# A change to a kernel

A Trainium2 kernel in raw Bass. Each change is traced through the code before it is run; then its result is given, and at the end why.

## The inputs

From the reference program:

~~~python
D_MODEL = 1024
BATCH = 1
SEQ = 256
DEPTH = 1
NORM_EPS = 1e-6
L2_EPS = 1e-6
ROPE_THETA = 500000.0
NEG_INF = -1e30
GDN_HEADS = 8
GDN_DK = 128
GDN_DV = 128
GDN_CONV = 4
GDN_CHUNK = 64
NSA_HEADS = 8
NSA_GROUPS = 2
NSA_REP = NSA_HEADS // NSA_GROUPS
NSA_DK = 128
NSA_DV = 128
ROT_DIM = NSA_DK // 4
CMP_LEN = 32
CMP_STRIDE = 16
SEL_LEN = 64
SEL_TOPK = 16
WINDOW = 512
Q_BLOCK = 128
SEL_FORCE = 1e4
MEM_LEN = 256
XATTN_HEADS = 4
XATTN_DH = 128
N_EXPERTS = 32
TOP_K = 4
D_EXPERT = D_MODEL
SWIGLU_LIMIT = 7.0
SWIGLU_ALPHA = 1.702
MOE_BLOCK = 256
IN_WIDTHS = (
    GDN_HEADS * GDN_DK,
    GDN_HEADS * GDN_DK,
    GDN_HEADS * GDN_DV,
    GDN_HEADS * GDN_DV,
    GDN_HEADS,
    GDN_HEADS,
    NSA_HEADS * NSA_DK,
    NSA_GROUPS * NSA_DK,
    NSA_GROUPS * NSA_DV,
    NSA_GROUPS * NSA_DK,
    NSA_GROUPS * NSA_DV,
    NSA_GROUPS * NSA_DK,
    NSA_GROUPS * NSA_DV,
    NSA_HEADS * 3,
    D_MODEL,
    D_MODEL,
)
D_IN = sum(IN_WIDTHS)
~~~

The reference program's inputs, by name, type and shape:

~~~text
x: float32 [1, 256, 1024]
mem: float32 [1, 256, 1024]
attn_norm_g: float32 [1, 1024]
w_in: float32 [1, 1024, 8744]
gdn_conv_w: float32 [1, 4, 3072]
gdn_a_log: float32 [1, 8]
gdn_dt_bias: float32 [1, 8]
gdn_norm_g: float32 [1, 128]
cmp_pe_k: float32 [1, 32, 128]
cmp_w1_k: float32 [1, 4096, 128]
cmp_w2_k: float32 [1, 128, 128]
cmp_pe_v: float32 [1, 32, 128]
cmp_w1_v: float32 [1, 4096, 128]
cmp_w2_v: float32 [1, 128, 128]
w_branch_a: float32 [1, 1024, 1024]
w_branch_b: float32 [1, 1024, 1024]
w_mix_out: float32 [1, 1024, 1024]
xattn_norm_g: float32 [1, 1024]
mem_norm_g: float32 [1, 1024]
xattn_w_q: float32 [1, 1024, 512]
xattn_w_kv: float32 [1, 1024, 1024]
xattn_w_o: float32 [1, 512, 1024]
ffn_norm_g: float32 [1, 1024]
router_w: float32 [1, 1024, 32]
router_b: float32 [1, 32]
w_gate_up: float32 [1, 32, 1024, 2048]
b_gate_up: float32 [1, 32, 2048]
w_down: float32 [1, 32, 1024, 1024]
b_down: float32 [1, 32, 1024]
final_norm_g: float32 [1024]
~~~

## The kernel

This version passes the check below. Parts that the changes do not touch are left out, as marked.

~~~python
import math
import numpy as np
import concourse.bass as bass
from concourse import mybir
from contextlib import ExitStack
P = 128
D = 1024
KT = D // P
SEQ = 256
TT = SEQ // P
HEADS = 8
GROUPS = 2
REP = HEADS // GROUPS
DH = 128
CONV = 4
ROT = 32
CMP_LEN, CMP_STRIDE = 32, 16
NCMP = (SEQ - CMP_LEN) // CMP_STRIDE + 1
XH = 4
NE = 32
TOPK = 4
# ... lines 22 to 29 left out
C_KC = C_NQ + D
KV = GROUPS * DH
C_VC, C_KS, C_VS, C_KW, C_VW = (C_KC + KV * i for i in range(1, 6))
C_NG = C_KC + 6 * KV
C_MA = C_NG + 3 * HEADS
C_MB = C_MA + D
K_ID, K_TRIU, K_STRICT, K_ONES, K_ZERO, K_CAUSAL, K_IOTA, K_CMPA = (P * i for i in range(8))
K_CMPM = K_CMPA + TT * NCMP
K_E = K_CMPM + TT * NCMP
K_SEL = K_E + NE
K_EPS = K_SEL + NE
NK = K_EPS + 1
R_ROT, R_COS, R_SIN = 0, ROT, ROT + SEQ
NR = ROT + 2 * SEQ
SLOT = 256
RING = 4
# ... lines 46 to 76 left out
def build(nc, a, dbg=None):
    f32, bf16, i32 = mybir.dt.float32, mybir.dt.bfloat16, mybir.dt.int32
    ALU, ACT, AX = mybir.AluOpType, mybir.ActivationFunctionType, mybir.AxisListType
    def cols(w, c0, k=KT, n=SLOT):
        return w[:, c0:c0 + n].rearrange("(k p) n -> p k n", p=P)
    w_in = a["w_in"]
    chunks = [cols(w_in, c) for c in range(0, 4 * D, SLOT)]
    chunks += [cols(w_in, C_NQ + c) for c in range(0, D, SLOT)]
    chunks += [cols(w_in, c) for c in (C_KC, C_VC, C_KS, C_KW)]
    chunks += [cols(w_in, C_MA + c) for c in range(0, D, SLOT)]
# ... lines 87 to 99 stand in the diff
    chunks += [cols(a["w_branch_b"], c) for c in range(0, D, SLOT)]
    N_MIX = len(chunks)
    chunks += [cols(a["w_mix_out"], c) for c in range(0, D, SLOT)]
    N_XQ = len(chunks)
    chunks += [cols(a["xattn_w_q"], c) for c in range(0, XH * DH, SLOT)]
    N_XO = len(chunks)
# ... lines 106 to 112 stand in the diff
    start_goal = [first_goal[1] + 50 * b + 2 for b in range(HEADS // 2)]
# ... lines 114 to 120 stand in the diff
    step_goal = [[ct_goal[-1] + 9 * i + 5, ct_goal[-1] + 9 * i + 9] for i in range(8)]
    all_goal = PRODUCTS * len(fillers)
    ctx = ExitStack()
    with ctx:
# ... lines 125 to 143 left out
        X = sb("X", [P, TT, D])
        hT = sb("hT", [P, KT, SEQ])
        C = sb("C", [P, NK])
        R = sb("R", [ROT, NR])
        ring = sb("ring", [P, RING, KT * SLOT])
# ... lines 149 to 155 left out
        w_rt = sb("w_rt", [P, KT, NE])
        TK = sb("TK", [P, 4, TT, HEADS])
        gates = sb("gates", [P, TT, 3 * HEADS])
        stat = sb("stat", [P, 5, 3, TT])
# ... lines 160 to 169 left out
        rowsA, rowsB, memx, Xn = E(P), E(P), E(TT, D), E(TT, D)
        mT = E(KT, SEQ)
# ... lines 172 to 199 left out
        vtok = E(2, TT, KV)
        blk = E(2, CMP_LEN, GROUPS * NCMP)
        S = [E(REP, SEQ) for _ in range(2)]
# ... lines 203 to 207 left out
        s1, s1g = E(2, GROUPS * NCMP), E(2, GROUPS * NCMP)
# ... lines 209 to 212 left out
        yaT, mixT = big[:, 8:16, :], big[:, 16:24, :]
        def tiles(i, *dims):
            v = big[:, i:i + 8, :].rearrange("p a b -> p (a b)")
            return v.rearrange("p (a b) -> p a b", b=dims[-1]) if len(dims) == 2 else v.rearrange("p (a b c) -> p a b c", b=dims[1], c=dims[2])
        x2n = tiles(0, TT, D)
# ... lines 218 to 226 stand in the diff
        blk_ok w1_act w2_mm w2_ok qcopy rope_mm rope_ok
        sc_mm sc_read mx_ok ex_ok pn_ok tp_mm tp_taken cs_mm cs_max cs_exp cs_ok ct_mm ct_ok pv_mm pv_ok
        zsig z_ok mb_ok mixed
        lg_mm lg_sub lg_exp lg_ok rk_mm pass_ok prep_ok
# ... lines 231 to 233 left out
        ring_in = [sem(f"ring_in{i}") for i in range(RING)]
        gu_in = [sem(f"gu_in{k}") for k in range(KT)]
        dn_in = [sem(f"dn_in{k}") for k in range(KT)]
        psum = ctx.enter_context(nc.psum_tensor("psum", [P, 8 * 512], f32))
        PB = [psum[:, 512 * i:512 * (i + 1)] for i in range(8)]
# ... lines 239 to 241 left out
        ones = C[:, K_ONES:K_ONES + P]
        eps = C[:, K_EPS:K_EPS + 1]
        one = C[:, K_ONES:K_ONES + 1]
        def gain(n):
            return colsA[:, CONV * 24 + 8 * n:CONV * 24 + 8 * n + 8]
# ... lines 247 to 251 left out
        x3n = M(TT, D)
# ... lines 253 to 265 left out
        fgb = rflat[:, 0:D]
        bselv = bselb.bitcast(bf16)
        rb = small[0:1, 0:NE]
        mbf = mb[:, :, :].rearrange("p a b -> p (a b)")
        at["rt"] = 0
        def RT(*dims):
# ... lines 272 to 281 stand in the diff
        wd = early[:, KT * 2 * D:EXPERT].rearrange("p (k n) -> p k n", k=KT)
        def sparse_step(i):
            g, br, t = i // 4, i // 2 % 2, i % 2
            return dict(q=lambda h: qr[:, g * REP + h, t * P:(t + 1) * P], k=lambda h: big[:, 20 + 2 * br + g, :],
                        n=t + 1, S=S[i % 2], PT=PT[br], t=t, gate=gates[:, t, :].rearrange("p (h b) -> p h b", b=3)[:, g * REP:(g + 1) * REP, 1 + br:2 + br])
        def memory_step(t):
            return dict(q=lambda h: xqT[:, h, t * P:(t + 1) * P], k=lambda h: xkT[:, h, :], n=TT, S=S2[t], PT=PTx, t=t, gate=None)
        steps = [sparse_step(i) for i in range(8)] + [memory_step(t) for t in range(TT)]
        smx, ssum = small[:, 64:72].rearrange("p (a b) -> p a b", a=2), small[:, 72:80].rearrange("p (a b) -> p a b", a=2)
        scope = dict(locals())
# ... lines 292 to 298 stand in the diff
                if n >= RING:
                    sp.wait_ge(s["proj_done"], n - RING + 1)
                k = src.shape[1]
                dst = ring[:, n % RING, 0:k * src.shape[2]].rearrange("p (k n) -> p k n", k=k)
                sp.dma_start(dst, src).then_inc(ring_in[n % RING], 16)
# ... lines 304 to 310 stand in the diff
                    sp.dma_start(w_rt[:, :, :], a["router_w"].rearrange("(k p) n -> p k n", p=P)).then_inc(s["rt_in"], 16)
                    sp.dma_start(rb, a["router_b"]).then_inc(s["rt_in"], 16)
            sp.wait_ge(s["pv_ok"], 4)
            sp.wait_ge(s["prep_ok"], 1)
            sp.wait_ge(s["mixed"], 4)
            for k in range(KT):
                sp.dma_start(wg[:, k, :], a["w_gate_up"][0, k * P:(k + 1) * P, :]).then_inc(gu_in[k], 16)
            for k in range(KT):
                sp.dma_start(wd[:, k, :], a["w_down"][0, k * P:(k + 1) * P, :]).then_inc(dn_in[k], 16)
            sp.wait_ge(s["proj_done"], N_END)
            sp.dma_start(fgb, a["final_norm_g"].rearrange("(o d) -> o d", o=1).to_broadcast([P, D])).then_inc(s["fg_in"], 16)
            def expert(n, e):
                for k in range(KT):
                    sp.wait_ge(s["gu_used"], n * KT + (k + 1 - KT))
                    sp.dma_start(wg[:, k, :], a["w_gate_up"][bass.ds(e, 1), k * P:(k + 1) * P, :].rearrange("o p n -> (o p) n")).then_inc(gu_in[k], 16)
                for k in range(KT):
                    sp.wait_ge(s["dn_used"], n * KT + (k + 1 - KT))
                    sp.dma_start(wd[:, k, :], a["w_down"][bass.ds(e, 1), k * P:(k + 1) * P, :].rearrange("o p n -> (o p) n")).then_inc(dn_in[k], 16)
            with sp.Fori(1, NE) as e:
                expert(e, e)
            sp.wait_ge(s["pass_ok"], 1)
            many = sp.value_load(npass[0:1, 0:1], min_val=0, max_val=SEQ)
            with sp.If(many > CAP):
# ... lines 334 to 347 stand in the diff
                return pe.matmul(out, lhsT, rhs, start=start, stop=stop)
            def tr(out, in_):
# ... lines 350 to 361 stand in the diff
            tr(PB[0][:, 0:P], rowsA)
            tr(PB[0][:, P:P + 65], rowsB[0:65, :]).then_inc(s["cols_tr"], 1)
            norm_T(0)
            pe.wait_ge(s["wba_in"], 32)
            pe.wait_ge(s["hT_n"], 4)
# ... lines 367 to 372 left out
            last.then_inc(s["ba_mm"], 1)
            def chunk(slot, nth, turn, src, tok=False, tiles=2, half=None, kt=KT):
                bank = PB[slot % 2]
                if half in (None, 0):
                    pe.wait_ge(ring_in[slot], nth)
                    pe.wait_ge(s["proj_taken"], turn)
# ... lines 379 to 387 left out
                if half in (None, 1):
                    last.then_inc(s["proj_done"], 1)
            def chunk_n(n, src, **kw):
                chunk(n % RING, 16 * (n // RING + 1), n + 1, src, **kw)
# ... lines 392 to 395 left out
            pe.wait_ge(s["tp_ok"], 1)
            pe.wait_ge(s["hT_n"], 8)
# ... lines 398 to 400 left out
            last.then_inc(s["tp_tr"], 1)
            filled = [0]
            def fill(goal):
                goal = min(goal, all_goal)
                for j in range(filled[0], goal):
                    n, i, k = fillers[j // PRODUCTS], j // KT % 2, j % KT
                    if (i, k) == (0, 0):
                        pe.wait_ge(ring_in[n % RING], 16 * (n // RING + 1))
                        pe.wait_ge(s["proj_taken"], n + 1)
                        if n == N_BA:
                            pe.wait_ge(s["z_ok"], 1)
                    out = PB[n % 2][:, i * SEQ:(i + 1) * SEQ]
                    src = mT if N_XKV <= n < N_VS else oaT if n >= N_BA else hT
                    if N_XKV + 2 <= n < N_VS:
                        last = mm(out, src[:, k, i * P:(i + 1) * P], rw(n % RING)[:, k, :], k == 0, k == KT - 1)
                    else:
                        last = mm(out, rw(n % RING)[:, k, i * P:(i + 1) * P], src[:, k, :], k == 0, k == KT - 1)
                    if (i, k) == (1, KT - 1):
                        last.then_inc(s["proj_done"], 1)
                filled[0] = max(filled[0], goal)
# ... lines 421 to 451 left out
            def after(b, part):
# ... lines 453 to 483 left out
                else:
                    pe.wait_ge(s["sqo_ok"], b + 1)
                    mm(PB[7], ones, flat2(sqo)).then_inc(s["so_mm"], 1)
# ... lines 487 to 495 left out
            for b in range(HEADS // 2):
# ... lines 497 to 503 left out
                for lv in range(1, LEVELS):
# ... lines 505 to 520 left out
                    fill(gap_goal[b][2 * lv - 1])
            for part in range(5):
# ... lines 523 to 542 stand in the diff
            mm(PB[4][:, 0:GROUPS * NCMP], w2[:, 0, :], s1[:, 0, :])
            for g in range(GROUPS):
                last = mm(PB[4][0:NCMP, 64 + g * DH:64 + (g + 1) * DH], s1[:, 1, g * NCMP:(g + 1) * NCMP], w2[:, 1, :])
            last.then_inc(s["w2_mm"], 1)
            fill(w2_goal)
            pe.wait_ge(s["rope_in"], 16)
            for r in range(6):
                if r >= 2:
                    pe.wait_ge(s["rope_ok"], r - 1)
                src = big[0:ROT, 8 + 2 * r:10 + 2 * r, :] if r < 4 else big[0:ROT, 20 + 2 * (r - 4):22 + 2 * (r - 4), :]
                mm(PB[2 + r % 2][0:ROT, :], R[:, R_ROT:R_ROT + ROT], src.rearrange("p a b -> p (a b)")).then_inc(s["rope_mm"], 1)
# ... lines 554 to 593 left out
            for g in range(GROUPS):
# ... lines 595 to 602 left out
                for h in range(REP):
                    o = PB[6 + h // 2][:, (h % 2) * SEQ:(h % 2 + 1) * SEQ]
                    mm(o, vc[:, g, :], PcT[:, g * REP + h, :], True, False)
                    for br in range(2):
                        mm(o, vtok[:, br, 0, g * DH:(g + 1) * DH], PT[br][:, 0, h, :], False, False)
# ... lines 608 to 621 stand in the diff
            pe.wait_ge(s["proj_taken"], N_XO + 2)
            scores(8)
# ... lines 624 to 627 left out
            for h in range(XH):
                o = PB[h // 2][:, (h % 2) * SEQ:(h % 2 + 1) * SEQ]
                for kt in range(TT):
                    last = mm(o, xv[:, kt, h * DH:(h + 1) * DH], PTx[:, kt, h, :], kt == 0, kt == 1)
# ... lines 632 to 653 stand in the diff
                    for tt in range(TT):
                        last = mm(PB[4 + k // 4][:, (k % 4) * P:(k % 4 + 1) * P], x3n[:, tt, k * P:(k + 1) * P], Pg[:, tt, :, :].rearrange("p a b -> p (a b)"), tt == 0, tt == 1)
# ... lines 656 to 713 left out
                    experts(t)
        @block.scalar
# ... lines 716 to 734 stand in the diff
            act.preload_act_table_set("natural_log_exp_and_others")
            act.wait_ge(s["sp_lin"], 1)
            fn(g1[:, 2, :], g1[:, 1, :], ACT.Exp, scale=-1.0)
            fn(abias[:, 2:3], abias[:, 0:1], ACT.Exp)
            act.drain()
            fn(g1[:, 3, :], g1[:, 2, :], ACT.Ln, bias=one[0:HEADS, :]).then_inc(s["sp_exp"], 1)
            act.wait_ge(s["gc_ok"], 1)
            fn(TP[:, 2, :], g1[:, 0, :], ACT.Exp)
            fn(g1[:, 2, :], GB[:, 0, :], ACT.Exp).then_inc(s["gc_exp"], 1)
            for h in range(HEADS):
                act.dma_start(GBrow[:, h, :], GB[h:h + 1, :, :].rearrange("p a b -> p (a b)")).then_inc(s["gbrow_in"], 16)
            act.wait_ge(s["pads"], 1)
            act.preload_act_table(ACT.Sigmoid)
            with act.Fori(0, 3) as it:
                for j in range(RING):
                    act.wait_ge(s["proj_done"], 4 * it + (j + 1))
                    act.wait_ge(s["conv_ok"], 4 * it + (j + 1))
                    fn(raw[:, j % 2, :, CONV - 1:], PB[j % 2].rearrange("p (a b) -> p a b", b=SEQ)).then_inc(s["proj_taken"], 1)
                    act.wait_ge(s["conv_ok"], 4 * it + (j + 3))
                    fn(csg[:, j % 2, :], cy[:, j % 2, :], ACT.Sigmoid).then_inc(s["sig_ok"], 1)
# ... lines 755 to 761 stand in the diff
                    n = fillers[drained[0]]
                    act.wait_ge(s["proj_done"], n + 1)
                    if n < N_XKV:
                        i = 2 * (n - N_Z)
                        fn(flat2(big[:, i:i + 2, :]), PB[n % 2]).then_inc(s["proj_taken"], 1)
                    elif n < N_XKV + 2:
                        act.wait_ge(s["qd_ok"], 4)
                        i = 2 * (n - N_XKV)
                        fn(flat2(xkT[:, i:i + 2, :]), PB[n % 2]).then_inc(s["proj_taken"], 1)
                    elif n < N_VS:
# ... lines 772 to 778 stand in the diff
                        fn(flat2(yaT[:, i:i + 2, :]), PB[n % 2]).then_inc(s["proj_taken"], 1)
                    drained[0] += 1
            for i in range(HEADS):
# ... lines 782 to 785 left out
                act.drain()
                fn(lnr[i % 2], lnr[i % 2], ACT.Exp, scale=-0.5).then_inc(s["rinv_g"], 1)
                act.wait_ge(s["dd_ok"], i + 1)
                fn(EDm[:, i, :, :], ddh[i % 2], ACT.Exp)
                fn(eG[:, i, :], PB[2 + i % 2][:, P:SEQ], ACT.Exp).then_inc(s["ed_ok"], 1)
                out(table_goal[i])
            def after(b, part):
# ... lines 793 to 798 left out
                elif part == 3:
                    act.wait_ge(s["o_mm"], b + 1)
                    fn(flat2(sqo), PB[5], ACT.Square).then_inc(s["sqo_ok"], 1)
                elif part == 4:
                    act.wait_ge(s["so_mm"], b + 1)
                    fn(flat2(lno), PB[7], ACT.Ln, scale=1.0 / DH, bias=eps)
                    act.drain()
                    fn(lno, lno, ACT.Exp, scale=-0.5).then_inc(s["lno_ok"], 1)
# ... lines 807 to 822 left out
                out(tail_goal[part])
            out(delta_goal)
# ... lines 825 to 837 stand in the diff
            fn(vc, PB[4][0:NCMP, 64:64 + KV].rearrange("p (a b) -> p a b", b=DH)).then_inc(s["w2_ok"], 1)
            out(cs_goal)
            act.wait_ge(s["cs_max"], 1)
            fn(sc, sc, ACT.Exp).then_inc(s["cs_exp"], 1)
            for r in range(4):
                act.wait_ge(s["ct_mm"], r + 1)
                fn(PcT[:, 2 * r:2 * r + 2, :].rearrange("p a b -> p (a b)"), PB[6 + r % 2][0:NCMP, :]).then_inc(s["ct_ok"], 1)
# ... lines 845 to 870 left out
            out(all_goal)
            act.preload_act_table(ACT.Sigmoid)
# ... lines 873 to 879 stand in the diff
                fn(xqT[:, i:i + 2, :].rearrange("p a b -> p (a b)"), PB[n % 2]).then_inc(s["proj_taken"], 1)
            exps(8)
            exps(9)
            turned(8)
            turned(9)
            for h in range(0, XH, 2):
# ... lines 886 to 892 stand in the diff
                act.wait_ge(s["pgt_mm"], t + 1)
                fn(PGT.rearrange("p a b c -> p (a b c)"), PB[2]).then_inc(s["pgt_ok"], 1)
                for e in range(2):
                    act.wait_ge(s["act_g"], 2 * t + (e + 1))
                    fn(sg, gg, ACT.Sigmoid, scale=ALPHA).then_inc(s["act_s"], 1)
# ... lines 898 to 905 left out
            many = act.value_load(npass[0:1, 0:1], min_val=0, max_val=SEQ)
            with act.If(many > CAP):
# ... lines 908 to 914 stand in the diff
            def tt(out, a0, a1, op):
                return dve.tensor_tensor(out, a0, a1, op)
            def ts(out, a0, s1, op, s2=None, op2=None):
                return dve.tensor_scalar(out, a0, s1, s2, op) if op2 is None else dve.tensor_scalar(out, a0, s1, s2, op, op2)
            def stt(out, a0, sc_, a1, op, op2):
                return dve.scalar_tensor_tensor(out, a0, sc_, a1, op, op2)
            def bc(v, n):
# ... lines 922 to 942 stand in the diff
            dr()
            stt(g1[:, 1, :], g1[:, 0, :], -1.0, g1[:, 0, :], ALU.mult, ALU.max).then_inc(s["sp_lin"], 1)
            dve.wait_ge(s["sp_exp"], 1)
            stt(g1[:, 2, :], g1[:, 0, :], 0.0, g1[:, 3, :], ALU.max, ALU.add)
# ... lines 947 to 957 left out
            dve.tensor_copy(TP[:, 1, :], GB[:, 0, :]).then_inc(s["gc_ok"], 1)
            dve.wait_ge(s["gc_exp"], 1)
            tt(TP[:, 3, :], g1[:, 2, :], GB[:, 1, :], ALU.mult).then_inc(s["tp_ok"], 1)
            dve.sem_inc(s["conv_ok"], 2)
            with dve.Fori(0, 3) as it:
                for j in range(RING):
                    dve.wait_ge(s["proj_taken"], 4 * it + (j + 3))
                    dve.wait_ge(s["mul_ok"], 4 * it + (j + 1))
                    for tap in range(CONV):
                        for i in range(2):
# ... lines 968 to 970 left out
                            last = ts(y, x, w, ALU.mult) if tap == 0 else stt(y, x, w, y, ALU.mult, ALU.add)
                        if tap < CONV - 1:
# ... lines 973 to 980 stand in the diff
            for i in range(HEADS):
                dve.wait_ge(s["bc_mm"], i + 1)
# ... lines 983 to 989 left out
                if i < 4:
                    stt(f, f, SCALE, flat2(lnr[i % 2]), ALU.mult, ALU.mult).then_inc(s["qk_ok"], 1)
# ... lines 992 to 997 left out
            def before(b, part):
# ... lines 999 to 1018 left out
                elif part == 3:
                    dr()
                    tt(Um[B], mid(ident, 4), dd, ALU.subtract).then_inc(s["u0_ok"], 1)
                elif part == 4:
                    tt(qd[B], cT[:, e, P:SEQ], eG[:, e, :], ALU.mult).then_inc(s["qd_ok"], 1)
            def after(b, part):
# ... lines 1025 to 1027 left out
                elif part == 2:
                    dve.wait_ge(s["ws_mm"], b + 1)
                    tt(vn, u[:, 1:4:2, :], PB[6][:, 0:SEQ].rearrange("p (a b) -> p a b", b=P), ALU.subtract).then_inc(s["vn_ok"], 1)
# ... lines 1031 to 1036 left out
            for b in range(HEADS // 2):
                B = b % 2
                for lv in range(1, LEVELS):
                    for half in range(2):
                        gap = 2 * lv - 2 + half
                        if half:
# ... lines 1043 to 1045 left out
                            tt(flat2(Um[B]), flat2(Um[B]), PB[4], ALU.subtract).then_inc(s["tu_ok"], 1)
# ... lines 1047 to 1052 left out
            dve.wait_ge(s["proj_taken"], N_XKV + 2)
            for v in range(2):
                for g in range(GROUPS):
                    win = big[:, 16 + 2 * v + g, :].rearrange("p (m b) -> p b m", b=CMP_STRIDE)
                    for half in range(2):
                        l = slice(half * CMP_STRIDE, (half + 1) * CMP_STRIDE)
                        pe_cols = colsB[:, CMP_LEN * v + half * CMP_STRIDE:CMP_LEN * v + (half + 1) * CMP_STRIDE]
                        last = tt(blk[:, v, l, g * NCMP:(g + 1) * NCMP], win[:, :, half:half + NCMP], bc(pe_cols, NCMP), ALU.add)
                last.then_inc(s["blk_ok"], 1)
            dve.wait_ge(s["zsig"], 1)
            tt(zs, zs, big[:, 0:8, :], ALU.mult)
# ... lines 1064 to 1070 stand in the diff
            cos, sin = R[:, R_COS:R_COS + SEQ], R[:, R_SIN:R_SIN + SEQ]
            for r in range(6):
                i = 8 + 2 * r if r < 4 else 20 + 2 * (r - 4)
                src = big[0:ROT, i:i + 2, :]
                dst = qr[0:ROT, 2 * r:2 * r + 2, :] if r < 4 else src
# ... lines 1076 to 1079 left out
                tt(dst, rt1, rt2, ALU.add).then_inc(s["rope_ok"], 1)
# ... lines 1081 to 1090 left out
            tt(sc2, sc2, bc(r1, NCMP), ALU.subtract).then_inc(s["cs_max"], 1)
# ... lines 1092 to 1104 left out
            tt(sc2, sc2, bc(r2, NCMP), ALU.mult).then_inc(s["cs_ok"], 1)
            def maxima(i):
# ... lines 1107 to 1112 left out
                src = psum[:, o:o + REP * w].rearrange("p (a b) -> p a b", b=w)
                dst = st["S"][:, :, 0:w]
                if i < 8:
                    m = C[:, K_CAUSAL - (n - 1) * P:K_CAUSAL + P]
                    stt(dst, src, SCALE, mid(m, REP), ALU.mult, ALU.add).then_inc(s["sc_read"], 1)
                else:
                    ts(dst, src, SCALE, ALU.mult).then_inc(s["sc_read"], 1)
# ... lines 1120 to 1122 left out
                ts(smx[:, i % 2, :], smx[:, i % 2, :], -1.0, ALU.mult).then_inc(s["mx_ok"], 1)
            def weights(i):
                st = steps[i]
                dst = st["S"][:, :, 0:st["n"] * P]
# ... lines 1127 to 1133 left out
                tt(dst, dst, bc(r, st["n"] * P), ALU.mult).then_inc(s["pn_ok"], 1)
# ... lines 1135 to 1141 left out
            dve.wait_ge(s["proj_taken"], N_BB + 2)
            for n in range(N_BB, N_MIX):
                f = slice(2 * (n - N_BB), 2 * (n - N_BB) + 2)
                dve.wait_ge(s["proj_done"], n + 1)
# ... lines 1146 to 1189 stand in the diff
            dr()
            dve.tensor_reduce(rsum, gate, AX.X, ALU.add)
            dr()
            dve.reciprocal(rsum, rsum)
# ... lines 1194 to 1201 stand in the diff
            dr()
            dve.tensor_copy(npass[0:1, 0:1], cmax[0:1, :]).then_inc(s["pass_ok"], 1)
            for p in range(PASSES):
                e = slice(p * NE, (p + 1) * NE)
# ... lines 1206 to 1226 left out
            def swiglu(t, e):
                dve.wait_ge(s["gu_used"], 16 * t + 8 * (e + 1))
                ts(gg, PB[0], LIMIT, ALU.min).then_inc(s["act_g"], 1)
                ts(uu, PB[1], LIMIT, ALU.min, -LIMIT, ALU.max).then_inc(s["gu_taken"], 1)
# ... lines 1231 to 1251 left out
            dve.sem_inc(s["gu_taken"], 1)
            dve.sem_inc(s["acc_ok"], 1)
# ... lines 1254 to 1259 left out
            many = dve.value_load(npass[0:1, 0:1], min_val=0, max_val=SEQ)
            with dve.If(many > CAP):
# ... lines 1262 to 1272 stand in the diff
                return pool.tensor_tensor(out, a0, a1, op)
            for n, src in ((0, "gdn_conv_w"), *enumerate(("attn_norm_g", "xattn_norm_g", "mem_norm_g", "ffn_norm_g"), 1)):
                r0, r1 = (0, CONV * 24) if n == 0 else (CONV * 24 + 8 * n - 8, CONV * 24 + 8 * n)
                v = a[src].rearrange("t (c d) -> (t c) d", d=P)
                pool.dma_start(rowsA[r0:r1, :], v).then_inc(s["rows_in"], 16)
            pool.dma_start(rowsB[0:32, :], a["cmp_pe_k"]).then_inc(s["rows_in"], 16)
            pool.dma_start(rowsB[32:64, :], a["cmp_pe_v"]).then_inc(s["rows_in"], 16)
            pool.dma_start(rowsB[64:65, :], a["gdn_norm_g"]).then_inc(s["rows_in"], 16)
            pool.dma_start(w_ba, cols(w_in, C_B, n=2 * HEADS)).then_inc(s["wba_in"], 16)
            pool.dma_start(w_ng, cols(w_in, C_NG, n=3 * HEADS)).then_inc(s["wba_in"], 16)
            pool.dma_start(abias[:, 0:1], a["gdn_a_log"].rearrange("o h -> h o")).then_inc(s["ab_in"], 16)
            pool.dma_start(abias[:, 1:2], a["gdn_dt_bias"].rearrange("o h -> h o")).then_inc(s["ab_in"], 16)
            pool.sem_inc(s["mul_ok"], 2)
            pool.memset(raw, 0.0).then_inc(s["pads"], 1)
# ... lines 1287 to 1290 left out
            pool.drain()
# ... lines 1292 to 1305 left out
            pool.wait_ge(s["proj_taken"], N_XKV + 2)
            pool.tensor_copy(qr, big[:, 8:16, :]).then_inc(s["qcopy"], 1)
            pool.wait_ge(s["w1_act"], 2)
            for c in range(3):
                src = a["b_gate_up"][:, c * D:(c + 1) * D] if c < 2 else a["b_down"]
                bs = bspl[:, c * D:(c + 1) * D]
                for i in range(3):
                    pool.dma_start(btmp[i * NE:(i + 1) * NE, :], src).then_inc(s["bias_in"], 16)
# ... lines 1314 to 1346 left out
~~~

## The check

Each version is built for the chip and then run in the instruction-level simulator with its race detector on. The run must end, and the outputs must be finite and agree with the reference within bounds. A version can fail by a data race, a semaphore race, a deadlock, NaN or inf, wrong values, a read of memory that it has not written, or a refusal by the build. The simulator fills memory that was never written with NaN and refuses most reads of bytes that still belong to an earlier tile. The race detector takes semaphore waits and drains, with what follows from them, as order. Queue order serves between TensorE's matmuls and transposes, except in the row-tile case below; on another engine it does not order a compute instruction's write after an earlier compute instruction's read, whatever the distance. It also counts as data races, when nothing orders them, two engines on one PSUM bank and 32-partition quadrant, reads included; two matmuls from different row tiles of one tiling mode into one bank and quadrant; and two Pool instructions in which different Q7 cores both read or both write the same 16 partitions, the cores being counted from each operand's start partition. A wait on an engine's compute instruction covers its earlier compute instructions. Most reads of SBUF or PSUM bytes last written under another tensor's name are refused, padding included.

## Change 1, to the kernel above

~~~diff
--- before.py
+++ after.py
@@ -87,13 +87,13 @@
     N_XKV = len(chunks)
     chunks += [cols(a["xattn_w_kv"], c) for c in range(0, 2 * XH * DH, SLOT)]
     N_VS = len(chunks)
-    chunks += [cols(w_in, c) for c in (C_VS, C_VW)]
-    N_W1 = len(chunks)
+    w1 = []
     for w in (a["cmp_w1_k"], a["cmp_w1_v"]):
         v = w.rearrange("(l d) f -> d l f", d=DH)
-        chunks += [v[:, l:l + CMP_LEN // 2, :] for l in (0, CMP_LEN // 2)]
-    N_MB = len(chunks)
-    chunks += [cols(w_in, C_MB + c) for c in range(0, D, SLOT)]
+        w1 += [v[:, l:l + CMP_LEN // 2, :] for l in (0, CMP_LEN // 2)]
+    w_mb = [cols(w_in, C_MB + c) for c in range(0, D, SLOT)]
+    chunks += [w1[0], cols(w_in, C_VS), w1[1], cols(w_in, C_VW), w1[2], w_mb[0], w1[3], *w_mb[1:]]
+    W1_AT, V_AT, MB_AT = ([N_VS + i for i in l] for l in ((0, 2, 4, 6), (1, 3), (5, 7, 8, 9)))
     N_BA = len(chunks)
     chunks += [cols(a["w_branch_a"], c) for c in range(0, D, SLOT)]
     N_BB = len(chunks)
@@ -106,7 +106,7 @@
     chunks += [cols(a["xattn_w_o"], c) for c in range(0, D, SLOT)]
     N_END = len(chunks)
     N_Z = 4 * D // SLOT - 4
-    fillers = [*range(N_Z, N_VS), *range(N_MB, N_BB)]
+    fillers = [*range(N_Z, N_VS), *MB_AT, *range(N_BA, N_BB)]
     PRODUCTS = 2 * KT
     table_goal = [8 * (i + 1) for i in range(HEADS)]
     first_goal = [table_goal[-1] + 6, table_goal[-1] + 12]
@@ -114,7 +114,8 @@
     gap_goal = [[start_goal[b] + 8 * (g // 2) + (3, 8)[g % 2] for g in range(2 * LEVELS - 2)] for b in range(HEADS // 2)]
     tail_goal = [gap_goal[-1][-1] + 6 * (i + 1) for i in range(5)]
     delta_goal = PRODUCTS * (N_VS - N_Z)
-    w1_goal, w2_goal = delta_goal + 4, delta_goal + 8
+    mb_goal = delta_goal + PRODUCTS
+    w1_goal, w2_goal = mb_goal + 4, mb_goal + 8
     rope_goal = [w2_goal + 2 * (i + 1) for i in range(6)]
     cs_goal = rope_goal[-1] + 20
     ct_goal = [cs_goal + 2 * (i + 1) for i in range(4)]
@@ -218,9 +219,9 @@
         S2 = [big[:, 8 + 4 * i:12 + 4 * i, :] for i in range(2)]
         PTx = tiles(16, TT, XH, SEQ)
         xqT, xoT = big[:, 24:28, :], big[:, 28:32, :]
-        names = """c_in rope_in rows_in x_in mem_in wba_in ab_in w2_in rt_in gbrow_in bias_in fg_in out_out
+        names = """x1_in c_in rope_in rows_in x_in mem_in wba_in ab_in w2_in rt_in gbrow_in bias_in fg_in out_out
         cols_tr cols_ok sq_n rinv_n xn_n tr_n hT_n
-        ba_mm ba_sig sp_lin sp_exp gc_ok gc_exp tp_ok tp_tr tk_ok pads
+        res_mm res_ok ba_mm ba_sig sp_lin sp_exp gc_ok gc_exp tp_ok tp_tr tk_ok pads
         proj_done proj_taken conv_ok sig_ok mul_ok
         lv_in sq_ok ss_mm rinv_g qk_ok bc_mm dd_ok ed_ok tab_ok pre_mm qkm_ok kd_ok vt_mm vb_ok u0_ok qd_ok t0_mm t0_ok lt_ok m1_mm m1_ok c_mm tu_ok
         u_mm u_ok w_ok s_mm s_ok ws_mm vn_ok o_mm sqo_ok so_mm lno_ok oa_ok
@@ -272,10 +273,12 @@
             return part(mbf, "rt", *dims)
         PASSES = SEQ // CAP
         NT = PASSES * NE + 2
-        lg, lw, msk, oh, eqm, cand, gate = (RT(TT, NE) for _ in range(7))
+        lg, lw, msk, cand, gate = (RT(TT, NE) for _ in range(5))
+        lwp, left = RT(TT, NE + 4), RT(TT, NE + 4)
+        top = RT(TT, 8)
         rankT, gateT = RT(NT, TT), RT(NT, TT)
         selT = RT(NT)
-        mx, m1, rsum = (RT(TT) for _ in range(3))
+        rsum = RT(TT)
         cmax = RT(1)
         npass = sb("npass", [1, 1], i32)
         wg = early[:, 0:KT * 2 * D].rearrange("p (k n) -> p k n", k=KT)
@@ -292,7 +295,8 @@
         block = ctx.enter_context(nc.Block())
         @block.sync
         def _(sp):
-            sp.dma_start(X[:, :, :], a["x"].rearrange("o (t p) d -> p (o t) d", p=P)).then_inc(s["x_in"], 16)
+            for t in range(TT):
+                sp.dma_start(X[:, t, :], a["x"][0, t * P:(t + 1) * P, :]).then_inc(s[("x_in", "x1_in")[t]], 16)
             sp.dma_start(C[:, :], a["tab"]).then_inc(s["c_in"], 16)
             sp.dma_start(memx, a["mem"].rearrange("o (t p) d -> p (o t) d", p=P)).then_inc(s["mem_in"], 16)
             for n, src in enumerate(chunks):
@@ -304,7 +308,7 @@
                 if n == RING:
                     sp.dma_start(levels, a["levels"]).then_inc(s["lv_in"], 16)
                     sp.dma_start(R[:, :], a["rope"]).then_inc(s["rope_in"], 16)
-                if n == N_VS:
+                if n == W1_AT[3]:
                     sp.wait_ge(s["oa_ok"], 4)
                     sp.dma_start(w2[:, 0, :], a["cmp_w2_k"]).then_inc(s["w2_in"], 16)
                     sp.dma_start(w2[:, 1, :], a["cmp_w2_v"]).then_inc(s["w2_in"], 16)
@@ -334,14 +338,10 @@
                 with sp.Fori(1, SEQ // CAP) as p:
                     with sp.Fori(0, NE) as e:
                         expert(p * NE + e, e)
-            sp.wait_ge(s["fin_ok"], 1)
-            sp.dma_start(a["out"].rearrange("o (t p) d -> p (o t) d", p=P), X[:, :, :]).then_inc(s["out_out"], 16)
-            if dbg:
-                for name, ap in dbg(scope):
-                    sp.dma_start(a["dbg_" + name], ap).then_inc(s["out_out"], 16)
-                sp.wait_ge(s["out_out"], 16 * (1 + len(dbg(scope))))
-            else:
-                sp.wait_ge(s["out_out"], 16)
+            for t in range(TT):
+                sp.wait_ge(s["fin_ok"], t + 1)
+                sp.dma_start(a["out"][0, t * P:(t + 1) * P, :], X[:, t, :]).then_inc(s["out_out"], 16)
+            sp.wait_ge(s["out_out"], 16 * TT)
         @block.tensor
         def _(pe):
             def mm(out, lhsT, rhs, start=True, stop=True):
@@ -350,12 +350,14 @@
                 n = in_.shape[0]
                 return pe.transpose(out, in_, C[0:n, K_ID:K_ID + n])
             def norm_T(n):
+                for t in range(TT):
+                    turn_tile(n, t)
+            def turn_tile(n, t):
                 src = x3n if n == 3 else Xn if n < 2 else x2n
-                pe.wait_ge(s["xn_n"], n + 1)
-                for b in range(4):
-                    for k in range(2):
-                        for t in range(TT):
-                            last = tr(PB[2 + b][:, k * SEQ + t * P:k * SEQ + (t + 1) * P], src[:, t, (2 * b + k) * P:(2 * b + k + 1) * P])
+                pe.wait_ge(s["xn_n"], 2 * n + t + 1)
+                for j in range(2):
+                    for k in range(4):
+                        last = tr(PB[2 + 2 * t + j][:, k * P:(k + 1) * P], src[:, t, (4 * j + k) * P:(4 * j + k + 1) * P])
                     last.then_inc(s["tr_n"], 1)
             pe.wait_ge(s["c_in"], 16)
             pe.wait_ge(s["rows_in"], 16 * 8)
@@ -523,20 +525,23 @@
                 after(3, part)
                 fill(tail_goal[part])
             fill(delta_goal)
-            for n in range(N_VS, N_W1):
-                chunk_n(n, hT, tok=True)
+            def compress(i):
+                n, v = W1_AT[i], i // 2
+                pe.wait_ge(ring_in[n % RING], 16 * (n // RING + 1))
+                if i % 2 == 0:
+                    pe.wait_ge(s["blk_ok"], v + 1)
+                for l in range(16):
+                    last = mm(PB[4 + v][:, 0:GROUPS * NCMP], ring[:, n % RING, l * P:(l + 1) * P], blk[:, v, 16 * (i % 2) + l, :], i % 2 == 0 and l == 0, i % 2 == 1 and l == 15)
+                last.then_inc(s["proj_done"], 1)
             pe.wait_ge(s["oa_ok"], 4)
             pe.wait_ge(s["tu_ok"], 6 * 4)
-            for v in range(2):
-                pe.wait_ge(s["blk_ok"], v + 1)
-                for l in range(CMP_LEN):
-                    n = N_W1 + 2 * v + l // 16
-                    if l % 16 == 0:
-                        pe.wait_ge(ring_in[n % RING], 16 * (n // RING + 1))
-                    w = ring[:, n % RING, (l % 16) * P:(l % 16 + 1) * P]
-                    last = mm(PB[4 + v][:, 0:GROUPS * NCMP], w, blk[:, v, l, :], l == 0, l == CMP_LEN - 1)
-                    if l % 16 == 15:
-                        last.then_inc(s["proj_done"], 1)
+            compress(0)
+            chunk_n(V_AT[0], hT, tok=True)
+            compress(1)
+            chunk_n(V_AT[1], hT, tok=True)
+            compress(2)
+            fill(mb_goal)
+            compress(3)
             fill(w1_goal)
             pe.wait_ge(s["w1_act"], 2)
             pe.wait_ge(s["w2_in"], 32)
@@ -608,14 +613,29 @@
                         last = mm(o[:, P:SEQ], vtok[:, br, 1, g * DH:(g + 1) * DH], PT[br][:, 1, h, P:SEQ], False, br == 1)
                     if h % 2:
                         last.then_inc(s["pv_mm"], 1)
+            def into_stream(n0, src, kt, n):
+                pe.wait_ge(s["proj_taken"], n0 + 2)
+                for t in range(TT):
+                    for c in range(4):
+                        slot = (n0 + c) % RING
+                        w = ring[:, slot, 0:kt * SLOT].rearrange("p (k n) -> p k n", k=kt)
+                        if t == 0:
+                            pe.wait_ge(ring_in[slot], 16 * ((n0 + c) // RING + 1))
+                        for k in range(kt):
+                            last = mm(PB[6 * t + c // 2][:, (c % 2) * SLOT:(c % 2 + 1) * SLOT], src[:, k, t * P:(t + 1) * P], w[:, k, :], k == 0, k == kt - 1)
+                        if t == 1:
+                            last.then_inc(s["proj_done"], 1)
+                        elif c % 2:
+                            last.then_inc(s["res_mm"], 1)
+                        if t == 1 and c == (1 if kt == KT else 2):
+                            turn_tile(n, 0)
             fill(all_goal)
             pe.wait_ge(s["pv_ok"], 4)
             for n in range(N_BB, N_MIX):
                 chunk_n(n, obT)
             pe.wait_ge(s["mixed"], 4)
-            for n in range(N_MIX, N_XQ):
-                chunk_n(n, mixT, tok=True)
-            norm_T(2)
+            into_stream(N_MIX, mixT, KT, 2)
+            turn_tile(2, 1)
             pe.wait_ge(s["hT_n"], 12)
             for n in range(N_XQ, N_XO):
                 chunk_n(n, hT)
@@ -632,22 +652,24 @@
                 if h % 2:
                     last.then_inc(s["pv_mm"], 1)
             pe.wait_ge(s["pv_ok"], 6)
-            for n in range(N_XO, N_END):
-                chunk_n(n, xoT, tok=True, kt=XH)
-            norm_T(3)
-            pe.wait_ge(s["hT_n"], 16)
+            into_stream(N_XO, xoT, XH, 3)
             pe.wait_ge(s["rt_in"], 32)
-            for t in range(TT):
-                mm(PB[0][:, t * NE:(t + 1) * NE], C[0:1, K_ONES:K_ONES + P], rb, True, False)
+            pe.wait_ge(s["proj_taken"], N_END + 2)
+            for t in range(TT):
+                if t:
+                    turn_tile(3, 1)
+                mm(PB[t][:, 0:NE], C[0:1, K_ONES:K_ONES + P], rb, True, False)
                 for k in range(KT):
-                    last = mm(PB[0][:, t * NE:(t + 1) * NE], hT[:, k, t * P:(t + 1) * P], w_rt[:, k, :], False, k == KT - 1)
-            last.then_inc(s["lg_mm"], 1)
+                    if k % 4 == 0:
+                        pe.wait_ge(s["hT_n"], 13 + 2 * t + k // 4)
+                    last = mm(PB[t][:, 0:NE], hT[:, k, t * P:(t + 1) * P], w_rt[:, k, :], False, k == KT - 1)
+                last.then_inc(s["lg_mm"], 1)
             pe.wait_ge(s["lg_ok"], 1)
-            mm(PB[1][:, 0:NE], C[:, K_STRICT:K_STRICT + P], msk[:, 0, :])
-            mm(PB[1][:, NE:2 * NE], ones, msk[:, 0, :], True, False)
-            mm(PB[1][:, NE:2 * NE], C[:, K_STRICT:K_STRICT + P], msk[:, 1, :], False, True)
-            mm(PB[1][:, 2 * NE:3 * NE], ones, msk[:, 0, :], True, False)
-            mm(PB[1][:, 2 * NE:3 * NE], ones, msk[:, 1, :], False, True).then_inc(s["rk_mm"], 1)
+            mm(PB[2][:, 0:NE], C[:, K_STRICT:K_STRICT + P], msk[:, 0, :])
+            mm(PB[2][:, NE:2 * NE], ones, msk[:, 0, :], True, False)
+            mm(PB[2][:, NE:2 * NE], C[:, K_STRICT:K_STRICT + P], msk[:, 1, :], False, True)
+            mm(PB[2][:, 2 * NE:3 * NE], ones, msk[:, 0, :], True, False)
+            mm(PB[2][:, 2 * NE:3 * NE], ones, msk[:, 1, :], False, True).then_inc(s["rk_mm"], 1)
             def gather(t):
                 pe.wait_ge(s["pg_ok"], t + 1)
                 for k in range(KT):
@@ -716,19 +738,19 @@
         def _(act):
             def fn(out, in_, f=ACT.Copy, **kw):
                 return act.activation(out, in_, f, **kw)
-            def norm(n, src, junk):
-                for t in range(TT):
-                    fn(junk[:, t, :], src[:, t, :], ACT.Square, accum_out=stat[:, n, 0, t:t + 1])
+            def norm(n, t, src, junk):
+                fn(junk[:, t, :], src[:, t, :], ACT.Square, accum_out=stat[:, n, 0, t:t + 1])
                 act.drain()
                 if n == 0:
                     act.wait_ge(s["c_in"], 16)
-                fn(stat[:, n, 1, :], stat[:, n, 0, :], ACT.Ln, scale=1.0 / D, bias=eps)
+                fn(stat[:, n, 1, t:t + 1], stat[:, n, 0, t:t + 1], ACT.Ln, scale=1.0 / D, bias=eps)
                 act.drain()
-                fn(stat[:, n, 2, :], stat[:, n, 1, :], ACT.Exp, scale=-0.5).then_inc(s["rinv_n"], 1)
+                fn(stat[:, n, 2, t:t + 1], stat[:, n, 1, t:t + 1], ACT.Exp, scale=-0.5).then_inc(s["rinv_n"], 1)
             act.sem_inc(s["proj_taken"], 2)
-            act.wait_ge(s["x_in"], 16)
             act.preload_act_table_set("natural_log_exp_and_others")
-            norm(0, X, Xn)
+            for t in range(TT):
+                act.wait_ge(s[("x_in", "x1_in")[t]], 16)
+                norm(0, t, X, Xn)
             act.wait_ge(s["ba_mm"], 1)
             fn(GB[:, 1, :], PB[6][0:HEADS, 0:SEQ], ACT.Sigmoid)
             fn(gates[:, :, :], PB[7][:, 0:TT * 3 * HEADS].rearrange("p (t n) -> p t n", t=TT), ACT.Sigmoid).then_inc(s["ba_sig"], 1)
@@ -755,7 +777,8 @@
             act.preload_act_table_set("natural_log_exp_and_others")
             act.wait_ge(s["mem_in"], 16)
             act.wait_ge(s["tr_n"], 4)
-            norm(1, memx, Xn)
+            for t in range(TT):
+                norm(1, t, memx, Xn)
             drained = [0]
             def out(goal):
                 while PRODUCTS * (drained[0] + 1) <= min(goal, all_goal):
@@ -772,7 +795,7 @@
                         i = SLOT * (n - N_XKV - 2)
                         fn(xv[:, :, i:i + SLOT], PB[n % 2].rearrange("p (a b) -> p a b", b=SLOT)).then_inc(s["proj_taken"], 1)
                     elif n < N_BA:
-                        i = 2 * (n - N_MB)
+                        i = 2 * MB_AT.index(n)
                         fn(flat2(mb[:, i:i + 2, :]), PB[n % 2]).then_inc(s["proj_taken"], 1)
                     else:
                         i = 2 * (n - N_BA)
@@ -825,13 +848,20 @@
             act.preload_act_table(ACT.Sigmoid)
             act.wait_ge(s["oa_ok"], 4)
             fn(zs, big[:, 0:8, :], ACT.Sigmoid).then_inc(s["zsig"], 1)
-            for n in range(N_VS, N_W1):
-                act.wait_ge(s["proj_done"], n + 1)
-                fn(vtok[:, n - N_VS, :, :].rearrange("p a b -> p (a b)"), PB[n % 2]).then_inc(s["proj_taken"], 1)
+            for i in range(2):
+                act.wait_ge(s["proj_done"], W1_AT[i] + 1)
+                if i == 0:
+                    act.sem_inc(s["proj_taken"], 1)
+                else:
+                    fn(s1g[:, 0, :], PB[4][:, 0:GROUPS * NCMP], ACT.Sigmoid).then_inc(s["proj_taken"], 1)
+                act.wait_ge(s["proj_done"], V_AT[i] + 1)
+                fn(vtok[:, i, :, :].rearrange("p a b -> p (a b)"), PB[V_AT[i] % 2]).then_inc(s["proj_taken"], 1)
             fn(big[:, 24:32, :], big[:, 24:32, :], ACT.Sigmoid)
-            for v in range(2):
-                act.wait_ge(s["proj_done"], N_W1 + 2 * v + 2)
-                fn(s1g[:, v, :], PB[4 + v][:, 0:GROUPS * NCMP], ACT.Sigmoid).then_inc(s["proj_taken"], 2)
+            act.wait_ge(s["proj_done"], W1_AT[2] + 1)
+            act.sem_inc(s["proj_taken"], 1)
+            out(mb_goal)
+            act.wait_ge(s["proj_done"], W1_AT[3] + 1)
+            fn(s1g[:, 1, :], PB[5][:, 0:GROUPS * NCMP], ACT.Sigmoid).then_inc(s["proj_taken"], 1)
             act.preload_act_table_set("natural_log_exp_and_others")
             act.wait_ge(s["w2_mm"], 1)
             fn(ccT, PB[4][:, 0:GROUPS * NCMP])
@@ -873,7 +903,9 @@
             fn(mb[:, :, :], mb[:, :, :], ACT.Sigmoid).then_inc(s["mb_ok"], 1)
             act.preload_act_table_set("natural_log_exp_and_others")
             act.wait_ge(s["proj_taken"], N_XQ + 2)
-            norm(2, X, x2n)
+            norm(2, 0, X, x2n)
+            act.wait_ge(s["res_ok"], 1)
+            norm(2, 1, X, x2n)
             for n in range(N_XQ, N_XO):
                 act.wait_ge(s["proj_done"], n + 1)
                 i = 2 * (n - N_XQ)
@@ -886,7 +918,9 @@
                 act.wait_ge(s["pv_mm"], 5 + h // 2)
                 fn(xoT[:, h:h + 2, :].rearrange("p a b -> p (a b)"), PB[h // 2]).then_inc(s["pv_ok"], 1)
             act.wait_ge(s["proj_taken"], N_END + 2)
-            norm(3, X, x3n)
+            norm(3, 0, X, x3n)
+            act.wait_ge(s["res_ok"], 2)
+            norm(3, 1, X, x3n)
             act.wait_ge(s["lg_sub"], 1)
             fn(gate, lw, ACT.Exp).then_inc(s["lg_exp"], 1)
             def experts(t):
@@ -908,7 +942,8 @@
                 with act.Fori(NE // 2, PASSES * (NE // 2)) as t:
                     experts(t)
             act.wait_ge(s["fin_acc"], 1)
-            norm(4, X, hT[:, :, :].rearrange("p (t k) n -> p t (k n)", t=TT))
+            for t in range(TT):
+                norm(4, t, X, hT[:, :, :].rearrange("p (t k) n -> p t (k n)", t=TT))
         @block.vector
         def _(dve):
             dr = dve.drain
@@ -922,21 +957,23 @@
                 return v.unsqueeze(len(v.shape)).to_broadcast([*v.shape, n])
             def mid(v, n):
                 return v.unsqueeze(1).to_broadcast([v.shape[0], n, *v.shape[1:]])
-            def scale_rows(n, src, dst):
-                dve.wait_ge(s["rinv_n"], n + 1)
-                for t in range(TT):
-                    last = ts(dst[:, t, :], src[:, t, :], stat[:, n, 2, t:t + 1], ALU.mult)
-                last.then_inc(s["xn_n"], 1)
-            def norm_out(n, dst):
-                for b in range(4):
-                    dve.wait_ge(s["tr_n"], 4 * n + b + 1)
-                    gcol = {0: gain(0), 1: gain(2), 2: gain(1), 3: gain(3)}[n]
-                    tt(dst[:, 2 * b:2 * b + 2, :], PB[2 + b].rearrange("p (a b) -> p a b", b=SEQ), bc(gcol[:, 2 * b:2 * b + 2], SEQ), ALU.mult).then_inc(s["hT_n"], 1)
+            def scale_rows(n, t, src, dst):
+                dve.wait_ge(s["rinv_n"], 2 * n + t + 1)
+                ts(dst[:, t, :], src[:, t, :], stat[:, n, 2, t:t + 1], ALU.mult).then_inc(s["xn_n"], 1)
+            def norm_out(n, t, dst):
+                gcol = {0: gain(0), 1: gain(2), 2: gain(1), 3: gain(3)}[n]
+                for j in range(2):
+                    dve.wait_ge(s["tr_n"], 4 * n + 2 * t + j + 1)
+                    f = slice(4 * j, 4 * j + 4)
+                    tt(dst[:, f, t * P:(t + 1) * P], PB[2 + 2 * t + j].rearrange("p (a b) -> p a b", b=P), bc(gcol[:, f], P), ALU.mult).then_inc(s["hT_n"], 1)
+            for t in range(TT):
+                scale_rows(0, t, X, Xn)
             dve.wait_ge(s["cols_tr"], 1)
             dve.tensor_copy(colsA[:, :], PB[0][:, 0:P])
             dve.tensor_copy(colsB[:, :], PB[0][:, P:P + 65])
-            scale_rows(0, X, Xn)
-            norm_out(0, hT)
+            dr()
+            for t in range(TT):
+                norm_out(0, t, hT)
             dve.wait_ge(s["ba_sig"], 1)
             dve.wait_ge(s["ab_in"], 32)
             ts(g1[:, 0, :], PB[6][0:HEADS, SEQ:2 * SEQ], abias[:, 1:2], ALU.add)
@@ -973,8 +1010,10 @@
                             dr()
                     last.then_inc(s["conv_ok"], 1)
             dve.wait_ge(s["mem_in"], 16)
-            scale_rows(1, memx, Xn)
-            norm_out(1, mT)
+            for t in range(TT):
+                scale_rows(1, t, memx, Xn)
+            for t in range(TT):
+                norm_out(1, t, mT)
             dve.wait_ge(s["tp_tr"], 1)
             dve.tensor_copy(TK[:, :, :, :].rearrange("p a b c -> p (a b c)"), PB[6][:, 0:4 * TT * HEADS]).then_inc(s["tk_ok"], 1)
             dr()
@@ -1064,7 +1103,7 @@
             dr()
             stt(flat2(oaT), flat2(oaT), colsB[:, 2 * CMP_LEN:2 * CMP_LEN + 1], flat2(zs), ALU.mult, ALU.mult).then_inc(s["z_ok"], 1)
             for v in range(2):
-                dve.wait_ge(s["proj_taken"], N_W1 + 2 * v + 4)
+                dve.wait_ge(s["proj_taken"], W1_AT[2 * v + 1] + 3)
                 tt(s1[:, v, :], s1g[:, v, :], PB[4 + v][:, 0:GROUPS * NCMP], ALU.mult).then_inc(s["w1_act"], 1)
             dve.wait_ge(s["qcopy"], 1)
             dve.wait_ge(s["rope_in"], 16)
@@ -1146,44 +1185,50 @@
                 tt(flat2(mixT[:, f, :]), flat2(mb[:, f, :]), PB[n % 2], ALU.mult).then_inc(s["proj_taken"], 1)
                 dr()
                 tt(mixT[:, f, :], mixT[:, f, :], yaT[:, f, :], ALU.add).then_inc(s["mixed"], 1)
-            def residual(n0, n1):
-                for n in range(n0, n1):
-                    dve.wait_ge(s["proj_done"], n + 1)
-                    v = X[:, :, (n - n0) * SLOT:(n - n0 + 1) * SLOT]
-                    tt(v, v, PB[n % 2].rearrange("p (a b) -> p a b", b=SLOT), ALU.add).then_inc(s["proj_taken"], 1)
-            residual(N_MIX, N_XQ)
-            scale_rows(2, X, x2n)
-            norm_out(2, hT)
+            def residual(n0, nth, t):
+                for j in range(2):
+                    if t == 0:
+                        dve.wait_ge(s["res_mm"], 2 * nth + j + 1)
+                    else:
+                        dve.wait_ge(s["proj_done"], n0 + 2 * j + 2)
+                    v = X[:, t, j * 512:(j + 1) * 512]
+                    last = tt(v, v, PB[6 * t + j], ALU.add)
+                    if t == 0:
+                        last.then_inc(s["proj_taken"], 2)
+                if t:
+                    last.then_inc(s["res_ok"], 1)
+            residual(N_MIX, 0, 0)
+            scale_rows(2, 0, X, x2n)
+            norm_out(2, 0, hT)
+            residual(N_MIX, 0, 1)
+            scale_rows(2, 1, X, x2n)
+            norm_out(2, 1, hT)
             maxima(8)
             maxima(9)
             weights(8)
             weights(9)
-            residual(N_XO, N_END)
-            scale_rows(3, X, x3n)
-            norm_out(3, hT)
-            dve.wait_ge(s["lg_mm"], 1)
-            lps = PB[0][:, 0:TT * NE].rearrange("p (a b) -> p a b", b=NE)
-            dve.tensor_copy(lg, lps)
-            dve.tensor_copy(lw, lps)
-            dve.memset(msk, 0.0)
-            dr()
-            for r in range(TOPK):
-                dve.tensor_reduce(mx, lw, AX.X, ALU.max)
+            dve.memset(lwp[:, :, NE:], 3e38)
+            residual(N_XO, 1, 0)
+            scale_rows(3, 0, X, x3n)
+            norm_out(3, 0, hT)
+            residual(N_XO, 1, 1)
+            def choose(t):
+                dve.wait_ge(s["lg_mm"], t + 1)
+                dve.tensor_copy(lg[:, t, :], PB[t][:, 0:NE])
+                dve.tensor_copy(lwp[:, t, 0:NE], PB[t][:, 0:NE])
                 dr()
-                if r == 0:
-                    dve.tensor_copy(m1, mx)
-                tt(eqm, lw, bc(mx, NE), ALU.is_equal)
+                dve.max(top[:, t, :], lg[:, t, :])
                 dr()
-                stt(cand, eqm, -1024.0, mid(C[:, K_E:K_E + NE], TT), ALU.mult, ALU.add)
+                ts(lw[:, t, :], lg[:, t, :], top[:, t, 0:1], ALU.subtract)
+                dve.memset(top[:, t, TOPK:], 3e38)
                 dr()
-                dve.tensor_reduce(rsum, cand, AX.X, ALU.min)
+                dve.match_replace(left[:, t, :], top[:, t, :], lwp[:, t, :], -3e38)
                 dr()
-                tt(oh, cand, bc(rsum, NE), ALU.is_equal)
-                dr()
-                tt(msk, msk, oh, ALU.add)
-                stt(lw, oh, -3e38, lw, ALU.mult, ALU.add)
-                dr()
-            tt(lw, lg, bc(m1, NE), ALU.subtract).then_inc(s["lg_sub"], 1)
+                return tt(msk[:, t, :], left[:, t, 0:NE], lg[:, t, :], ALU.is_lt)
+            scale_rows(3, 1, X, x3n)
+            choose(0)
+            norm_out(3, 1, hT)
+            choose(1).then_inc(s["lg_sub"], 1)
             dr().then_inc(s["lg_ok"], 1)
             dve.wait_ge(s["lg_exp"], 1)
             tt(gate, gate, msk, ALU.mult)
@@ -1194,8 +1239,8 @@
             dr()
             tt(gate, gate, bc(rsum, NE), ALU.mult)
             dve.wait_ge(s["rk_mm"], 1)
-            stt(cand.rearrange("p a b -> p (a b)"), PB[1][:, 0:TT * NE], 1.0, msk.rearrange("p a b -> p (a b)"), ALU.add, ALU.mult)
-            dve.tensor_reduce(cmax[0:1, :], PB[1][0:1, 2 * NE:3 * NE], AX.X, ALU.max)
+            stt(cand.rearrange("p a b -> p (a b)"), PB[2][:, 0:TT * NE], 1.0, msk.rearrange("p a b -> p (a b)"), ALU.add, ALU.mult)
+            dve.tensor_reduce(cmax[0:1, :], PB[2][0:1, 2 * NE:3 * NE], AX.X, ALU.max)
             dve.memset(rankT[:, PASSES * NE:, :], -1.0)
             dve.memset(gateT[:, PASSES * NE:, :], 0.0)
             dve.memset(selT[:, PASSES * NE:], 0.0)
@@ -1262,11 +1307,10 @@
                 with dve.Fori(NE // 2, PASSES * (NE // 2)) as t:
                     experts(t)
             dr().then_inc(s["fin_acc"], 1)
-            dve.wait_ge(s["rinv_n"], 5)
             dve.wait_ge(s["fg_in"], 16)
             for t in range(TT):
-                last = stt(X[:, t, :], X[:, t, :], stat[:, 4, 2, t:t + 1], fgb, ALU.mult, ALU.mult)
-            last.then_inc(s["fin_ok"], 1)
+                dve.wait_ge(s["rinv_n"], 9 + t)
+                stt(X[:, t, :], X[:, t, :], stat[:, 4, 2, t:t + 1], fgb, ALU.mult, ALU.mult).then_inc(s["fin_ok"], 1)
         @block.gpsimd
         def _(pool):
             def tt(out, a0, a1, op=ALU.mult):
~~~

### Trace

1. Hunks in order.
 - Chunk list: interleaves w1, V and mb chunks and gives W1_AT, V_AT, MB_AT.
 - `fillers`, `mb_goal`: later goals move by 16 products.
 - `names`: x1_in, res_mm, res_ok.
 - RT buffers: lwp, left, top in; oh, eqm, mx, m1 out.
 - SP: X loaded and stored in halves; w2 loaded at chunk W1_AT[3].
 - PE: `turn_tile` (banks 2 to 5), `compress` (banks 4, 5), `into_stream` (banks 0, 1, 6, 7), logits in banks 0 and 1, ranks in bank 2.
 - Act: norm per tile, new drain order with two `sem_inc`.
 - DVE: `scale_rows`, `norm_out`, `residual` per tile; `choose` with max and match_replace; split final norm.

2. Chunk numbers. 16 + 4 + 4 + 4 gives N_XKV=28, so N_VS=32. Then 32 w1[0], 33 VS, 34 w1[1], 35 VW, 36 w1[2], 37 mb0, 38 w1[3], 39 to 41 mb1 to mb3. N_BA=42, N_BB=46, N_MIX=50, N_XQ=54, N_XO=56, N_END=60. A w1 piece is 16×128=2048 columns, exactly a slot. Load n waits `proj_done` n-3, and every chunk, compress included, increments it once in order.

3. The proj_taken ledger around the mix. It starts at 2, so 34 after chunk 31. Act: wait proj_done 33, `sem_inc` gives 35; vtok[0] gives 36; s1g[0] gives 37; vtok[1] gives 38; `sem_inc` for 36 gives 39; `out(mb_goal)` takes 37 (16·21 = mb_goal) and gives 40; s1g[1] gives 41. PE: chunk 33 into bank 1 needs 34 (chunk 31 read), chunk 35 needs 36 (33 read), chunk 37 needs 38 (35 read), chunk 39 needs 40 (37 read). DVE waits 34+3=37 and 38+3=41, which are the s1g instructions. All counts agree.

4. Can a bare `act.sem_inc(s["proj_taken"], 1)` overtake an earlier activation's increment? The wait before the first is proj_done 33, from compress(0), which waits for blk_ok, a ring slot, oa_ok and tu_ok, not for chunk 31's copy. So only Act's own order puts the copy's increment ahead. The Trainium skill's PSUM page warns that sequencer-only semaphore ops may fire while engine work is in flight; on that reading PE's wait for 34 could be met by the wrong increment, and chunk 33 would write bank 1 while Act reads it. The same holds for the second `sem_inc` and chunk 35's copy. The check's rule says that a wait on an engine's compute instruction covers its earlier compute instructions, which orders the two if `sem_inc` counts as such an instruction. This remains the main doubt rather than a proved failure.

5. Compress banks. compress(0) and (1) accumulate in bank 4, (2) and (3) in bank 5; the chunk products in between use bank 1, so no start flag clears a group. Act reads bank 4 after proj_done 35 while PE may write bank 5. DVE reads bank 4 only after 37, past Act's read. w2 products enter bank 4 after w1_act 2. `blk_ok` is waited at i=0 and i=2. Closed.

6. Does fill starve? After mb_goal, chunk 39 ends at +16, 40 at +32, 41 at +48. Chunk 40 needs 41 (38 taken, before w1_act). Chunk 41 starts inside cs_goal (+40) and needs chunk 39 taken; Act's `out(cs_goal)` follows w2_ok and takes 39 and 40. Chunk 42 starts at +48, within step_goal[0][0]=+53; z_ok precedes s1 on DVE. The per-step drains are left out, but their goals are shared and all move alike.

7. w2 load at n=38: `oa_ok` 4 does not depend on chunk 38 or later, and PE waits w2_in only after compress(3). No cycle. The first mb write now comes earlier, after proj_done 38; where mb is placed is left out.

8. First norm. `norm(0,t)` waits its own X half. rinv_n 1, 2; xn_n 1, 2; tr_n 1 to 4; hT_n 1 to 4. A tile puts 4×128=512 columns into bank 2+2t+j, and DVE reads it as [4,128]. colsA is copied from bank 0, then `dr()`, before `gain` uses it. PE's chunk 0 writes bank 0 only after hT_n 4, which follows those copies. Act overwrites Xn for the memory after tr_n 4. The second norm gives 3, 4 and 5 to 8, matching PE's hT_n 8.

9. `into_stream(50, mixT, 8, 2)`. Waits proj_taken 52: chunk 49 read. t=0: c=0,1 to bank 0, res_mm 1; c=2,3 to bank 1, res_mm 2. DVE adds each and increments by 2: 54, 56. Act waits 56 = N_XQ+2, then norm(2,0). PE at t=1 fills bank 6 (proj_done 51, 52), then turn_tile(2,0) waits xn_n 5: this needs only t=0 work, so it is reachable. Then bank 7 gives 53, 54. DVE `residual(...,1)` waits 52 and 54, then res_ok 1, which lets norm(2,1) start. norm_out(2,0) waits tr_n 9, 10, issued before chunk c=2; no cycle. Banks 6 and 7 were freed by pv_ok 4. Slots 2, 3, 0, 1 hold all four chunks; the load of 54 waits 51, after both tiles read chunk 50.

10. x2n is big 0:8, mixT is 16:24, so the junk write for tile 0 misses what PE still reads. Chunk 54 waits hT_n 12, past DVE's reads of banks 0 and 1.

11. `into_stream(56, xoT, 4, 3)`. XQ takes give 58, the waited value; banks 0 and 1 were freed by pv_ok 6. res_mm 3, 4; proj_taken 60, 62 = N_END+2. turn_tile(3,0) comes after c=2 and waits xn_n 7. x3n's placement by `M` is left out; whether it meets xoT cannot be settled from these lines.

12. Router. PE's bank 0 write waits 62, past residual reads. t=0 waits hT_n 13, 14; lg_mm 1. DVE: scale_rows(3,1) gives xn_n 8, choose(0) reads bank 0 while PE transposes into banks 4 and 5; norm_out(3,1) gives 15, 16; PE then finishes bank 1. No cycle, no shared bank. Ranks go to bank 2 after lg_ok, past norm_out(3,0).

13. `choose`. max yields 8 sorted values over 32 columns; the subtract reads top[0:1] while memset writes top[4:], disjoint. match_replace looks for four logits and four 3e38 values; lwp carries four pads of 3e38, written by the memset after `weights(9)`. Replaced entries are -3e38, so `is_lt` against lg gives 1 on exactly four, first occurrence on ties; others compare equal and give 0. Drains stand between dependent steps. Act's lw read waits lg_sub on the later msk instruction, covering the subtract. RT grows by 28 columns (480+3 against 448+7). msk needs no memset, being fully written.

14. Final norm: rinv_n 9, 10 = 9+t. DVE rewrites X[:,0] after Act's read of it; Act then reads X[:,1]. fin_ok 1, 2 gate two stores, and out_out waits the full 32.

15. Weighing: all ledgers, banks and pads close. The riskiest place is the bare `sem_inc` among proj_taken increments, held by Act's order and the covering rule; next come the unseen placements of mb and x3n. No printed line gives a certain failure, so a pass is forecast.

Verdict before the run: it passes the check (chance of passing: 72 in 100).

### Result

The version failed with a semaphore race.

~~~text
SemaphoreRace: Activation (I-3119) increments semaphore 134:proj_taken from 34 to 35 and is not ordered after PE (I-1600)'s wait for it >= 34, which can be met by Activation (I-3112) (incremented it to 33), Activation (I-3114) (incremented it to 34) and also by Activation (I-3112) (incremented it to 33) and this update: on hardware the wait may pass after either.
~~~

## Trying a fix

Step 4 found this: PE (I-1600) is chunk 33's wait for 34, and Activation (I-3119) is the first bare `sem_inc`, unordered behind I-3114. The second, before `out(mb_goal)`, has the same slip against chunk 37's wait for 38. Each increment needs a drain of earlier activations.

~~~diff
--- before.py
+++ after.py
@@ -852,5 +852,5 @@
                 act.wait_ge(s["proj_done"], W1_AT[i] + 1)
                 if i == 0:
-                    act.sem_inc(s["proj_taken"], 1)
+                    act.drain().then_inc(s["proj_taken"], 1)
                 else:
                     fn(s1g[:, 0, :], PB[4][:, 0:GROUPS * NCMP], ACT.Sigmoid).then_inc(s["proj_taken"], 1)
@@ -859,5 +859,5 @@
             fn(big[:, 24:32, :], big[:, 24:32, :], ACT.Sigmoid)
             act.wait_ge(s["proj_done"], W1_AT[2] + 1)
-            act.sem_inc(s["proj_taken"], 1)
+            act.drain().then_inc(s["proj_taken"], 1)
             out(mb_goal)
             act.wait_ge(s["proj_done"], W1_AT[3] + 1)
~~~

Each drain completes only after the earlier activations and their increments, so 35 follows 34 and 39 follows 38. The counts stay the same. A drain waits only for Act's own work, so it adds no cycle between engines. The remaining risk is a second fault hidden by the first, likely in the left-out placements of `mb` or `x3n`; the printed ledgers and banks close, which favours a pass. Chance of passing: 76 in 100.

The patched version passed the check.

The run confirms that the order was missing and that the two drain increments pass the check; the patched version was not run on a chip. The patch cures the fault, and the counts stay as they were. The increments now also wait for the `zs` and `big[:, 24:32, :]` sigmoids. "Each increment needs a drain" is too strong: an increment on a later activation also has that order. No run tested the second hunk alone.

## Why change 1 failed

For a wait for at least a count, an uncounted increment is safe when it is ordered after the wait or after the increments that the wait counted. The bare one had neither. Its own wait, for `proj_done` 33, is met by `compress(0)`, which PE issues before chunk 33's wait; and by the Trainium skill's PSUM page the sequencer waits only for earlier instructions to be dispatched, not for them to complete.

Before the change `proj_taken` was raised here on the `vtok` and `s1g` activations themselves.

By that page a chip is exposed too: chunk 33's matmul could write bank 1 while Act reads it, a PSUM collision. Not run.

The trace in hindsight. Step 4 found the place, the wait and the bank, and even cited the right page, then set it aside: the two are ordered "if `sem_inc` counts as such an instruction". That was left unchecked. The covering rule speaks of a wait on an engine's compute instruction; the PSUM page lists semaphore ops as sequencer-only, a separate class. `act.sem_inc(s["proj_taken"], 1)` is therefore not covered. The same step had already shown that `compress(0)` carries no order from chunk 31's copy, so the race followed from the printed code.

Step 3's counts add up, but they presume that the increments land in program order. Step 5 leans on the same order where it puts DVE's wait for 37 past Act's read of bank 4: nothing printed keeps the second bare increment, which waits only for `proj_done` 37, from supplying 37 before `s1g[0]`'s. In the patched version the drain does. Step 15 is false in saying that all ledgers close and that no printed line gives a certain failure.

To carry over. Where a change adds a bare `sem_inc` to a semaphore that the same engine's instructions also raise, check whether it could meet a wait before an earlier instruction's increment lands. Behind an earlier compute instruction's increment, the queue order of a `sem_inc` alone does not rule that out. An order after that wait does, and so does an order after the increments that the wait counts, as from an increment on a drain or on a later compute instruction of that engine.
